# A change to a kernel

A Trainium2 kernel in raw Bass. Each change is traced through the code before it is run; then its result is given, and at the end why.

## The inputs

From the reference program:

~~~python
D_MODEL = 1024
BATCH = 1
SEQ = 512
DEPTH = 1
D_MIX = D_MODEL
D_LRU = D_MIX // 2
D_CONV = D_MIX - D_LRU
LRU_HEADS = 8
LRU_HEAD_DIM = D_LRU // LRU_HEADS
LRU_CONV_WIDTH = 4
LRU_C = 8.0
LRU_A_MIN = 0.9
LRU_A_MAX = 0.999
CONV_GROUPS = 8
CONV_GROUP_DIM = D_CONV // CONV_GROUPS
CONF_KERNEL = 31
PEER_HEADS = 8
PEER_N_KEYS = 128
PEER_N_EXPERTS = PEER_N_KEYS ** 2
PEER_D_QUERY = 256
PEER_HALF = PEER_D_QUERY // 2
PEER_TOPK = 16
PEER_BLOCK = 128
EPS = 1e-6
DEPTH_2 = 2
N_A_LAYERS = DEPTH_2 // 2
N_B_LAYERS = DEPTH_2 - N_A_LAYERS
MEM_TOKENS = 256
D_FF = 2816
HEAD_DIM = 64
MEM_HEADS = 4
MEM_WIDTH = MEM_HEADS * HEAD_DIM
MLSTM_HEADS = 4
MLSTM_HEAD_DIM = 192
MLSTM_WIDTH = MLSTM_HEADS * MLSTM_HEAD_DIM
MLSTM_CHUNK = 128
CONV_WIDTH = 4
DILATED_GROUPS = ((128, 1), (512, 4), (2048, 16))
HEADS_PER_GROUP = 4
N_DIL_HEADS = HEADS_PER_GROUP * len(DILATED_GROUPS)
DIL_WIDTH = N_DIL_HEADS * HEAD_DIM
A_IN_WIDTH = 4 * MLSTM_WIDTH + 2 * MLSTM_HEADS + MEM_WIDTH
def setup_inputs(seed=0):
    out = dict(first_inputs(seed))
    for name, value in second_inputs(seed + 1).items():
        if name != "x":
            out[name + "_2"] = value
    return out
def setup_inputs(seed=0):
    import zlib
    import numpy as np
    out = dict(_drawn_inputs(seed))
    spreads = {}
    factors = {'lru_b_rg': 6.167,
     'lru_b_ig': 5.49,
     'beta_lru': 3.066,
     'beta_conv': 2.846,
     'ffn1_norm_2': 4.884,
     'ffn2_norm_2': 5.554,
     'mix_norm_2': 4.38,
     'mem_norm_2': 8.0,
     'mem_q_norm_2': 8.0,
     'mem_k_norm_2': 8.0,
     'a_h_norm_2': 5.69,
     'b_q_norm_2': 8.0,
     'kv_norm_2': 8.0,
     'kv_k_norm_2': 8.0,
     'rel_bias_2': 3.005}
    for name, (base, spread) in spreads.items():
        noise = np.random.default_rng([zlib.crc32(name.encode()), seed]).standard_normal(out[name].shape)
        drawn = base * np.exp(spread * noise) if base else spread * noise
        out[name] = __import__('jax').numpy.asarray(drawn.astype(out[name].dtype))
    for name, factor in factors.items():
        out[name] = (out[name] * factor).astype(out[name].dtype)
    return out
~~~

## The kernel

This version passes the check below. Parts that the changes do not touch are left out, as marked.

~~~python
from contextlib import ExitStack
import concourse.bass as bass
import numpy as np
# ... lines 4 to 9 stand in the diff
AX = mybir.AxisListType.X
P = 128
T = 512
D = 1024
DC = D // P
TT = T // P
EPS = 1e-6
NEG = -1e30
LRU_C4 = 4
LRU_TAPS, LRU_LEFT = 4, 2
CONF_TAPS, CONF_LEFT = 31, 15
HEADS, KEYS, TOPK = 8, 128, 16
HP = 2 * HEADS
EXPERT_GROUP = 8
EXPERT_GROUPS = KEYS // EXPERT_GROUP
FF = 2816
FC = FF // P
MEM_T, MEM_HEADS, HD = 256, 4, 64
LAYERS = 2
ATT_SCALE = HD ** -0.5
# ... lines 30 to 39 left out
SLOTS = 4
PANEL = DC * P
PARTS = 2
VEC = {}
def _vec_columns():
    at = 0
    for name, n in (("mix_g", 8), ("ffn_g", 8), ("final_g", 8), ("ffn1_g", 16), ("ffn2_g", 16),
# ... lines 47 to 51 left out
        VEC[name] = at
        at += n
    return at
# ... lines 55 to 58 left out
class Machine:
    def __init__(self, nc, ctx):
        self.nc, self.ctx = nc, ctx
# ... lines 62 to 71 left out
        self.bank = [ctx.enter_context(nc.psum_tensor(f"bank{b}", [P, T], FP)) for b in range(8)]
# ... lines 73 to 84 left out
        self.vector_order = Order(self.sem("vector_order"))
        self.scalar_order = Order(self.sem("scalar_order"))
    def tensor(self, name, *dims, dt=FP, ctx=None):
        return (ctx or self.ctx).enter_context(self.nc.sbuf_tensor(name, [P, *dims], dt))
    def sem(self, name):
        if name not in self.sems:
            self.sems[name] = self.ctx.enter_context(self.nc.semaphore(name))
            self.reached[name] = 0
        return self.sems[name]
    def v(self, name, column=0):
        at = VEC[name] + column
        return self.vec[:, at:at + 1]
class Space:
    def __init__(self, m, ctx, name, floats):
        self.m, self.floats, self.at = m, floats, 0
        m.spaces += 1
        self.region = m.tensor(f"{name}_space{m.spaces}", floats, ctx=ctx)
    def cut(self, at, *dims):
        n = int(np.prod(dims))
        assert at + n <= self.floats, (at, dims)
        flat = self.region[:, at:at + n]
        if len(dims) == 1:
            return flat
        if len(dims) == 2:
            return flat.rearrange("p (a b) -> p a b", a=dims[0])
        return flat.rearrange("p (a b c) -> p a b c", a=dims[0], b=dims[1])
    def take(self, *dims):
        view = self.cut(self.at, *dims)
        self.at += int(np.prod(dims))
        return view
class Scratch:
    def __init__(self, space, at):
        self.space, self.at = space, at
    def cut(self, at, *dims):
        return self.space.cut(self.at + at, *dims)
class Count:
    def __init__(self, m, name, total):
        self.sem, self.base = m.sem(name), m.reached[name] if name in m.reached else 0
# ... lines 123 to 125 left out
        self.sem, self.n = sem, 0
    def step(self, eng, ins):
        ins.then_inc(self.sem, 1)
        self.n += 1
        eng.wait_ge(self.sem, self.n)
# ... lines 131 to 134 left out
def panel(dram, j, width=None, column=0):
    return dram[bass.ds(j, 1), :, column:column + (width or PANEL)].rearrange("o p n -> p (o n)")
# ... lines 137 to 139 left out
def split_high(m, act, p, s, width=PANEL):
# ... lines 141 to 143 left out
    m.nc.scalar.activation(m.w_hi[:, s % PARTS, 0:width], m.ring[:, s, 0:width], ACT.Copy).then_inc(m.high, 1)
# ... lines 145 to 149 left out
def split_low(m, pool, n, widths=(PANEL,)):
    first = m.panels
    body = len(widths) * SLOTS if len(widths) > 1 else SLOTS
    with pool.Fori(0, n // body) as i:
        for k in range(body):
            s, width = k % SLOTS, widths[k % len(widths)]
            pool.wait_ge(m.high, i * body + (first + k + 1))
            m.nc.gpsimd.tensor_tensor(m.w_lo[:, s % PARTS, 0:width], m.ring[:, s, 0:width],
                                      m.w_hi[:, s % PARTS, 0:width].bitcast(FP), ALU.subtract).then_inc(m.low, 1)
# ... lines 159 to 164 left out
        ins = m.nc.tensor.matmul(out, w_lo, hi(c), start=False, stop=(last and c == chunks - 1))
# ... lines 166 to 170 left out
def weight_panels(m, sp, dram, n, ahead):
    if n > SLOTS:
        with sp.Fori(1, n // SLOTS) as i:
# ... lines 174 to 177 left out
def panel_products(m, pe, n):
    first, fill0 = m.panels, m.fills // SLOTS
    with pe.Fori(0, n // SLOTS) as i:
# ... lines 181 to 184 left out
def add_squares(m, dve, c):
    x = m.x[:, c, :]
    sq = m.sum if c == 0 else m.square[:, c % 2, :]
    m.vector_order.step(dve, m.nc.vector.tensor_tensor(sq[:, :] if c == 0 else sq, x, x, ALU.mult))
    if c:
        m.vector_order.step(dve, m.nc.vector.tensor_tensor(m.sum[:, :], m.sum[:, :], sq, ALU.add))
def start(m, io, ahead):
# ... lines 192 to 194 left out
    with nc.Block() as block:
        @block.sync
        def _(sp):
# ... lines 198 to 201 left out
            sp.sem_inc(m.low, SLOTS)
# ... lines 203 to 212 left out
        def _(pe):
            pe.sem_inc(m.used, PARTS)
            pe.sem_inc(m.hidden, 2)
            for b in range(SLOTS):
                pe.sem_inc(m.bank_free[b], 1)
# ... lines 218 to 220 left out
def rms(m, src, dst, gain, chunks, width, scratch=None, residual=False):
# ... lines 222 to 229 left out
    with ExitStack() as ctx:
        space = scratch or Space(m, ctx, "norm", 10 * width)
        sq, out = space.cut(0, 4, width), space.cut(0, 8, width)
        root, inv = space.cut(8 * width, width), space.cut(9 * width, width)
        with nc.Block() as block:
# ... lines 235 to 263 left out
            def _(dve):
                dve.wait_ge(rooted.sem, rooted.base + 1)
                m.vector_order.step(dve, nc.vector.reciprocal(inv, root))
# ... lines 267 to 272 left out
                elif residual:
                    dve.wait_ge(high.sem, high.base + 2)
                    m.vector_order.step(dve, nc.vector.tensor_tensor(m.sum[:, :], out[:, 0, :], out[:, 1, :], ALU.add))
                    for c in range(2, chunks):
                        dve.wait_ge(high.sem, high.base + c + 1)
                        m.vector_order.step(dve, nc.vector.tensor_tensor(m.sum[:, :], m.sum[:, :], out[:, c, :], ALU.add))
    if callable(dst) and not residual:
        m.reached["norm_high"] -= chunks
def input_high(m, act, chunks, value, dst, scaled, high):
    for c in range(chunks):
        act.wait_ge(scaled.sem, scaled.base + c + 1)
        m.nc.scalar.activation(m.n_hi[:, dst + c, :], value(c), ACT.Copy).then_inc(high.sem, 1)
def input_low(m, eng, ops, chunks, value, dst, high):
    for c in chunks:
        eng.wait_ge(high.sem, high.base + c + 1)
        ops.tensor_tensor(m.n_lo[:, dst + c, :], value(c), m.n_hi[:, dst + c, :].bitcast(FP), ALU.subtract)
def norm_x(m, name, column=0, dst=0):
    rms(m, lambda c: m.x[:, c, :], dst, lambda c: m.v(name, column + c), DC, T, residual=True)
def linear_add(m, dram, ahead):
    nc = m.nc
    first, turn0 = m.panels, m.panels // SLOTS
    with nc.Block() as block:
# ... lines 295 to 308 left out
        def _(dve):
            for c in range(DC):
                dve.wait_ge(m.used, used_count(first + c))
                m.vector_order.step(dve, nc.vector.tensor_tensor(m.x[:, c, :], m.x[:, c, :], m.bank[c % 4][:, :], ALU.add))
                dve.sem_inc(m.bank_free[c % 4], 1)
# ... lines 314 to 316 left out
def hybrid_mixer(m, io, ahead):
    with ExitStack() as ctx:
        space = Space(m, ctx, "hybrid", 29904)
# ... lines 320 to 323 left out
def hybrid_branches(m, io, space, ahead):
    nc = m.nc
    C4 = LRU_C4
    take = space.take
# ... lines 328 to 358 left out
    with nc.Block() as block:
# ... lines 360 to 392 left out
        def _(act):
# ... lines 394 to 396 left out
            kinds = [(x_pad, ACT.Copy, LRU_LEFT), (g_gelu, ACT.Gelu_apprx_tanh, 0), (glu_pad, ACT.Copy, CONF_LEFT),
                     (b_sig, ACT.Sigmoid, 0)]
            for j in range(4 * C4):
# ... lines 400 to 404 left out
                act.sem_inc(m.bank_free[j % 4], 1)
                act.sem_inc(in_evac, 1)
# ... lines 407 to 427 left out
        def _(dve):
            order = m.vector_order
# ... lines 430 to 504 left out
    with nc.Block() as block:
# ... lines 506 to 515 left out
        def _(dve):
# ... lines 517 to 520 left out
            for c in range(C4):
                dve.wait_ge(rooted, c + 1)
                m.vector_order.step(dve, nc.vector.reciprocal(std[:, c, :], std[:, c, :]))
                nc.vector.tensor_tensor(std[:, c, :], std[:, c, :], conv[:, c, :], ALU.mult).then_inc(scaled, 1)
        @block.scalar
        def _(act):
            for c in range(C4):
                act.wait_ge(centred, c + 1)
                nc.scalar.activation(sq[:, c, :], conv[:, c, :], ACT.Square).then_inc(squared, 1)
            for c in range(C4):
                act.wait_ge(summed, c + 1)
                nc.scalar.activation(std[:, c, :], m.bank[4 + c][:, :], ACT.Sqrt, bias=m.eps, scale=1.0 / HD)\
                  .then_inc(rooted, 1)
            for c in range(C4):
                act.wait_ge(scaled, c + 1)
                nc.scalar.activation(conv[:, c, :], std[:, c, :], ACT.Silu, bias=V("conf_nb", c),
                                     scale=V("conf_g", c))
    return inv, conv
ROUTE_GROUPS = 5
SPREAD_GROUPS = 4
# ... lines 541 to 546 stand in the diff
    split_next(m, act, turn, s)
    act.wait_ge(m.used, turn * SLOTS + used_count(s))
    act.wait_ge(stored[s], turn * 16 + 16 * (1 - u_turn))
    m.nc.scalar.activation(buffers[:, s, :], m.bank[s][:, :], ACT.Gelu_apprx_tanh).then_inc(activated, 1)
    act.wait_ge(activated, turn * SLOTS + (s + 1 - u_turn * SLOTS))
    act.sem_inc(m.bank_free[s], 1)
def route(m, io, found):
    nc = m.nc
    first = m.panels
    u_first = first + HP
    U = ROUTE_GROUPS * EXPERT_GROUP
    side = m.sem("route_keys_loaded")
    q_ready = m.sem("route_q_ready")
    s_done = m.sem("route_scores_done")
    s_evac = m.sem("route_scores_evacuated")
    activated = m.sem("parked_activated")
    stored = [m.sem(f"parked_stored{s}") for s in range(SLOTS)]
    NEVER = -3.0e38
    with ExitStack() as ctx:
        space = Space(m, ctx, "route", 28000)
        take = space.take
        q = take(HP, T)
        keys = take(HP, KEYS)
        s = take(TT * HP, KEYS)
        s2 = take(HP, KEYS)
        cand = take(HEADS, TOPK * TOPK)
# ... lines 573 to 577 left out
        ts = take(HEADS, TOPK)
        pos = take(HEADS, TOPK).bitcast(U32)
        part = take(2, HEADS * TOPK).bitcast(U32)
        partf = take(2, HEADS * TOPK)
        buffers = take(SLOTS, T)
        with nc.Block() as block:
            @block.sync
            def _(sp):
                sp.dma_start(keys, io["keys"]).then_inc(side, 16)
                weight_panels(m, sp, io["w_q"], HP, panels_ahead(io["experts"]))
                with sp.Fori(0, U // SLOTS) as i:
                    for k in range(SLOTS):
                        load_panel(m, sp, i * SLOTS + (u_first + SLOTS + k), k, panel(io["experts"], i * SLOTS + SLOTS + k))
                        sp.wait_ge(activated, i * SLOTS + k + 1)
                        sp.dma_start(panel(io["parked"], i * SLOTS + k, T), buffers[:, k, :]).then_inc(stored[k], 16)
                sp.wait_ge(side, 16)
            @block.gpsimd
            def _(pool):
                for k in range(SLOTS):
                    pool.sem_inc(stored[k], 16)
                split_low(m, pool, HP + U)
            @block.tensor
            def _(pe):
# ... lines 601 to 603 left out
                for k in range(4 * TT):
# ... lines 605 to 607 left out
                    for j in range(4 * b, 4 * b + 4):
                        ins = nc.tensor.matmul(m.bank[4 + b][:, (j % 4) * P:(j % 4 + 1) * P],
                                               q[:, j, t * P:(t + 1) * P], keys[:, j, :], start=(j % 4 == 0),
                                               stop=(j % 4 == 3), skip_group_check=True)
# ... lines 612 to 616 left out
            def _(act):
                for j in range(HP):
                    split_next(m, act, first // SLOTS + j // SLOTS, j % SLOTS)
                    act.wait_ge(m.used, used_count(first + j))
                    m.scalar_order.step(act, nc.scalar.activation(q[:, j, :], m.bank[j % 4][:, :], ACT.Copy))
                    act.sem_inc(m.bank_free[j % 4], 1)
                    act.sem_inc(q_ready, 1)
                for k in range(4 * TT):
                    act.wait_ge(s_done, k + 1)
                    nc.scalar.activation(s[:, 4 * k:4 * k + 4, :].rearrange("p a b -> p (a b)"),
                                         m.bank[4 + k % 4][:, :], ACT.Copy).then_inc(s_evac, 1)
                with act.Fori(0, U // SLOTS) as i:
                    for k in range(SLOTS):
                        activate(m, act, buffers, i + u_first // SLOTS, k, u_first // SLOTS, activated, stored)
            @block.vector
            def _(dve):
                order, vec = m.vector_order, nc.vector
                count16 = m.const[:, COUNT:COUNT + TOPK]
                for t in range(TT):
# ... lines 636 to 650 left out
                    order.step(dve, vec.tensor_tensor(
                        cand.rearrange("p h (a b) -> p h a b", a=TOPK),
                        halves[:, :, 0, :].unsqueeze(3).to_broadcast([P, HEADS, TOPK, TOPK]),
                        halves[:, :, 1, :].unsqueeze(2).to_broadcast([P, HEADS, TOPK, TOPK]), ALU.add))
                    vec.tensor_copy(idxf, idx)
                    for h in range(HEADS):
                        ins = vec.max(ts[:, h, 0:8], cand[:, h, :])
                    order.step(dve, ins)
                    for h in range(HEADS):
# ... lines 660 to 662 left out
                    for h in range(HEADS):
                        ins = vec.max(ts[:, h, 8:16], cand2[:, h, :])
                    order.step(dve, ins)
                    for h in range(HEADS):
                        vec.max_index(pos[:, h, 8:16], ts[:, h, 8:16], cand2[:, h, :])
                    base = found[:, t, :]
                    order.step(dve, vec.tensor_tensor(base[:, 2 * P:3 * P].rearrange("p (h k) -> p h k", h=HEADS), ts,
                                                      ts[:, :, 0:1].to_broadcast([P, HEADS, TOPK]), ALU.subtract))
                    flat = pos.rearrange("p h k -> p (h k)")
                    vec.tensor_scalar(part[:, 0, :], flat, 4, None, ALU.logical_shift_right)
                    order.step(dve, vec.tensor_scalar(part[:, 1, :], flat, TOPK - 1, None, ALU.bitwise_and))
                    order.step(dve, vec.tensor_copy(partf, part))
                    index = idxf.rearrange("p (h w) k -> p h w k", w=2)
                    hots = hot.rearrange("p (h k) a -> p h k a", h=HEADS)
                    for w in range(2):
                        order.step(dve, vec.tensor_tensor(
                            hot, partf[:, w, :].unsqueeze(2).to_broadcast([P, HEADS * TOPK, TOPK]),
                            count16.unsqueeze(1).to_broadcast([P, HEADS * TOPK, TOPK]), ALU.is_equal))
                        order.step(dve, vec.tensor_tensor(
                            hots, hots, index[:, :, w, :].unsqueeze(2).to_broadcast([P, HEADS, TOPK, TOPK]), ALU.mult))
                        order.step(dve, vec.tensor_reduce(base[:, w * P:(w + 1) * P], hot, AX, ALU.add))
    m.panels += HP + U
    m.fills += HP + U
def spread_gates(m, io, found):
    nc = m.nc
    first, turn0, fill0 = m.panels, m.panels // SLOTS, m.fills // SLOTS
    U0 = ROUTE_GROUPS * EXPERT_GROUP
# ... lines 690 to 695 stand in the diff
    rows_ready = m.sem("spread_rows_ready")
    done = m.sem("spread_products")
    evac = m.sem("spread_evacuated")
    gate_stored = [m.sem(f"spread_stored{h}") for h in range(2)]
    expd = m.sem("spread_exp")
# ... lines 701 to 715 stand in the diff
                dve.wait_ge(expd, 1)
                e = found[:, :, 2 * P:3 * P].rearrange("p t (h k) -> p t h k", h=HEADS)
                m.vector_order.step(dve, nc.vector.tensor_reduce(total, e, AX, ALU.add))
# ... lines 719 to 736 stand in the diff
                for h in range(2):
                    pool.sem_inc(gate_stored[h], 16)
                split_low(m, pool, U)
            @block.tensor
            def _(pe):
                pe.sem_inc(evac, BATCHES)
                pe.wait_ge(gated, 1)
                for t in range(TT):
                    for w in range(3):
# ... lines 746 to 752 stand in the diff
                        pe.wait_ge(m.bank_free[s], i + (fill0 + 1))
# ... lines 754 to 774 stand in the diff
                        act.wait_ge(gate_stored[r], i * 16 + 16)
                        for s in range(SLOTS):
# ... lines 777 to 783 stand in the diff
                                                     ACT.Copy).then_inc(evac, 1)
            @block.sync
            def _(sp):
                with sp.Fori(0, U // SLOTS // 2) as i:
                    for r in range(2):
                        for s in range(SLOTS):
                            k = r * SLOTS + s
                            load_panel(m, sp, i * (2 * SLOTS) + (first + SLOTS + k), s,
                                       panel(io["experts"], i * (2 * SLOTS) + (U0 + SLOTS + k)))
                            sp.wait_ge(activated, i * (2 * SLOTS) + (U0 + k + 1))
                            sp.dma_start(panel(io["parked"], i * (2 * SLOTS) + (U0 + k), T), buffers[:, s, :])\
                              .then_inc(stored[s], 16)
                        sp.wait_ge(evac, i * (2 * SLOTS * BATCHES) + (r + 1) * SLOTS * BATCHES + BATCHES)
                        sp.dma_start(G[:, :, bass.ds(i * 2 + r, 1), :].rearrange("p g o n -> p (g o) n"),
                                     stage[r].rearrange("p (g j) t -> p g (j t)", g=EXPERT_GROUPS))\
                          .then_inc(gate_stored[r], 16)
                for s in range(SLOTS):
                    sp.wait_ge(stored[s], 16 + 16 * (U0 + U) // SLOTS)
                for r in range(2):
# ... lines 803 to 805 left out
def parked_experts(m, io):
# ... lines 807 to 809 left out
    U0 = (PARKED - LATE_GROUPS) * E
    u_first, u_turn = m.panels, (m.panels - U0) // SLOTS
    first, turn0, fill0 = m.panels + U, (m.panels + U) // SLOTS, (m.fills + U) // SLOTS
    N = PARKED * E
    activated = m.sem("parked_activated")
    stored = [m.sem(f"parked_stored{s}") for s in range(SLOTS)]
# ... lines 816 to 819 left out
    with ExitStack() as ctx:
        space = Space(m, ctx, "parked", 2 * E * T + (2 + SLOTS) * T)
        gates = space.take(T // SPREAD_T, E * SPREAD_T)
        value = space.take(E, T)
        tmp = space.take(2, T)
        buffers = space.take(SLOTS, T)
        hi = [m.tensor(f"parked_high{h}", E, T, dt=FR, ctx=ctx) for h in range(2)]
        lo = [m.tensor(f"parked_low{h}", E, T, dt=FR, ctx=ctx) for h in range(2)]
        by_token = gates.rearrange("p n (j t) -> p n j t", j=E)
        def gate(dve, g, h, c):
            nc.vector.tensor_tensor(tmp[:, c % 2, :].rearrange("p (n t) -> p n t", t=SPREAD_T),
                                    value[:, c, :].rearrange("p (n t) -> p n t", t=SPREAD_T),
# ... lines 832 to 835 left out
            nc.vector.tensor_tensor(lo[h][:, c, :], tmp[:, c % 2, :], hi[h][:, c, :].bitcast(FP), ALU.subtract)\
              .then_inc(gated, 1)
        with nc.Block() as block:
            @block.sync
            def _(sp):
                def fetch(g):
                    sp.wait_ge(gated, g * E + E)
                    sp.dma_start(gates, io["gates"][bass.ds(g, 1)].rearrange("o p n t -> p (o n) t")).then_inc(fetched, 16)
                    sp.dma_start(value, io["parked"][bass.ds(g * E, E)].rearrange("a p t -> p a t")).then_inc(fetched, 16)
# ... lines 845 to 848 left out
                for k in range(U):
                    load_panel(m, sp, u_first + SLOTS + k, k % SLOTS, panel(io["experts"], U0 + SLOTS + k))
                    sp.wait_ge(activated, U0 + k + 1)
                    sp.dma_start(panel(io["parked"], U0 + k, T), buffers[:, k % SLOTS, :]).then_inc(stored[k % SLOTS], 16)
                for s in range(SLOTS):
                    sp.wait_ge(stored[s], 16 + 16 * (U0 + U) // SLOTS)
                with sp.Fori(0, PARKED - 1) as g:
# ... lines 856 to 862 left out
            def _(act):
                for k in range(U):
                    activate(m, act, buffers, (u_first + k) // SLOTS, k % SLOTS, u_turn, activated, stored)
                with act.Fori(0, PARKED) as g:
# ... lines 867 to 869 left out
            def _(pe):
# ... lines 871 to 879 left out
                with pe.Fori(0, PARKED // 2) as i:
# ... lines 881 to 883 left out
            def _(dve):
# ... lines 885 to 888 left out
                dve.sem_inc(gated, E)
# ... lines 890 to 897 left out
                with dve.Fori(0, PARKED // 2 - 1) as i:
# ... lines 899 to 905 left out
def experts(m, io, ahead):
# ... lines 907 to 917 left out
    with ExitStack() as ctx:
        space = Space(m, ctx, "experts", E * T + (SLOTS + 2) * T)
        gates = space.take(T // SPREAD_T, E * SPREAD_T)
        buffers = space.take(SLOTS, T)
        tmp = space.take(2, T)
        hi = m.tensor("expert_high", E, T, dt=FR, ctx=ctx)
        lo = m.tensor("expert_low", E, T, dt=FR, ctx=ctx)
        by_token = gates.rearrange("p n (j t) -> p n j t", j=E)
        with nc.Block() as block:
            @block.sync
            def _(sp):
                def fetch(g):
                    sp.wait_ge(gated, g * E + E)
                    sp.dma_start(gates, io["gates"][bass.ds(g + PARKED, 1)].rearrange("o p n t -> p (o n) t"))\
                      .then_inc(fetched, 16)
                with sp.Fori(0, GROUPS - 1) as g:
# ... lines 934 to 950 left out
            def _(pe):
                with pe.Fori(0, GROUPS) as g:
# ... lines 953 to 965 left out
            def _(act):
                with act.Fori(0, GROUPS) as g:
                    for k in range(2 * E):
                        s = k % SLOTS
                        split_next(m, act, g * ROUND + (turn0 + k // SLOTS), s)
                        if k < E:
# ... lines 972 to 976 left out
                            act.sem_inc(m.bank_free[s], 1)
            @block.vector
            def _(dve):
                def group(g, last):
                    dve.wait_ge(fetched, g * 16 + 16)
                    dve.wait_ge(m.used, g * (2 * E) + used_count(first - 1))
                    for c in range(E):
                        dve.wait_ge(activated, g * E + (c + 1))
                        nc.vector.tensor_tensor(tmp[:, c % 2, :].rearrange("p (n t) -> p n t", t=SPREAD_T),
                                                buffers[:, c % SLOTS, :].rearrange("p (n t) -> p n t", t=SPREAD_T),
# ... lines 987 to 990 left out
                        nc.vector.tensor_tensor(lo[:, c, :], tmp[:, c % 2, :], hi[:, c, :].bitcast(FP), ALU.subtract)\
                          .then_inc(gated, 1)
                    for c in range(DC):
                        dve.wait_ge(m.used, g * (2 * E) + used_count(first + E + c))
                        ins = nc.vector.tensor_tensor(m.x[:, c, :], m.x[:, c, :], m.bank[c % SLOTS][:, :], ALU.add)
                        if last:
                            m.vector_order.step(dve, ins)
                            dve.sem_inc(m.bank_free[c % SLOTS], 1)
# ... lines 999 to 1001 left out
                dve.sem_inc(gated, E)
                with dve.Fori(0, GROUPS - 1) as g:
# ... lines 1004 to 1008 left out
def turns(eng, n, unrolled):
    if unrolled:
        yield from range(n)
    else:
        with eng.Fori(0, n) as i:
            yield i
def swiglu(m, gate_w, up_w, down_w, ahead):
# ... lines 1016 to 1023 left out
    with ExitStack() as ctx:
        sg = m.square
        hi = m.tensor(f"hidden_high{run}", FC, T, dt=FR, ctx=ctx)
        lo = m.tensor(f"hidden_low{run}", FC, T, dt=FR, ctx=ctx)
        at = lambda t, f: t[:, bass.ds(f, 1), :].rearrange("p o t -> p (o t)")
        with nc.Block() as block:
            @block.sync
            def _(sp):
                with sp.Fori(1, FC // 2) as i:
# ... lines 1033 to 1047 left out
            def _(pe):
                panel_products(m, pe, 2 * FC)
                pe.wait_ge(ready.sem, ready.base + FC + 2)
                with pe.Fori(0, 2) as i:
# ... lines 1052 to 1060 left out
            def _(act):
                with act.Fori(0, FC // 2) as i:
# ... lines 1063 to 1074 left out
            def _(dve):
                with dve.Fori(0, FC // 2) as i:
                    for v in range(2):
# ... lines 1078 to 1083 left out
                        dve.sem_inc(m.bank_free[2 * v + 1], 1)
                        nc.vector.tensor_copy(at(hi, f), sg[:, v, :]).then_inc(high.sem, 1)
                        dve.wait_ge(high.sem, f + (high.base + 1))
                        nc.vector.tensor_tensor(at(lo, f), sg[:, v, :], at(hi, f).bitcast(FP), ALU.subtract)\
                          .then_inc(ready.sem, 1)
                for c in range(DC):
                    dve.wait_ge(m.used, used_count(down + 3 * c + 2))
                    x = m.x[:, c, :]
                    m.vector_order.step(dve, nc.vector.scalar_tensor_tensor(
                        out=x, in0=m.bank[c % 4][:, :], scalar=0.5, in1=x, op0=ALU.mult, op1=ALU.add))
                    dve.sem_inc(m.bank_free[c % 4], 1)
# ... lines 1095 to 1098 left out
def head_rms(m, src, dst, gain, chunks, width, scratch):
# ... lines 1100 to 1106 left out
    with nc.Block() as block:
# ... lines 1108 to 1129 left out
        def _(dve):
            for c in range(chunks):
                dve.wait_ge(rooted.sem, rooted.base + c + 1)
                m.vector_order.step(dve, nc.vector.reciprocal(root[:, c % 4, :], root[:, c % 4, :]))
                nc.vector.scalar_tensor_tensor(out=dst(c), in0=src(c), scalar=gain(c), in1=root[:, c % 4, :],
                                               op0=ALU.mult, op1=ALU.mult).then_inc(scaled.sem, 1)
def memory_keys_values(m, io, contexts):
    nc = m.nc
    kept = [Space(m, ctx, "memory", 4 * MEM_T) for ctx in reversed(contexts)][::-1]
# ... lines 1139 to 1143 left out
    done = m.sem("memory_products")
    read = m.sem("memory_read")
    with ExitStack() as own:
        scratch = Space(m, own, "memory_norm", 10 * MEM_T)
        space = Space(m, own, "memory_inputs", (1 + LAYERS) * DC * MEM_T + LAYERS * DC * 2 * MEM_HEADS * HD)
# ... lines 1149 to 1160 left out
        with nc.Block() as block:
# ... lines 1162 to 1167 left out
            def _(pe):
                for i in range(LAYERS):
# ... lines 1170 to 1172 left out
                    for j in range(4):
# ... lines 1174 to 1181 left out
                        ins.then_inc(done, 1)
            @block.scalar
            def _(act):
                for k in range(4 * LAYERS):
                    i, j = divmod(k, 4)
                    act.wait_ge(done, k + 1)
                    dst = keys[i][:, j, :] if j < 2 else values[i][:, j - 2, :]
                    nc.scalar.activation(dst, m.bank[4 + j][:, 0:MEM_T], ACT.Copy).then_inc(read, 1)
# ... lines 1190 to 1192 left out
class Head:
    def __init__(self, q, k, value, span, bias, group, chunk, off):
        self.q, self.k, self.value, self.span = q, k, value, span
        self.bias, self.group, self.chunk, self.off = bias, group, chunk, off
def memory_heads(q, memory, first_group, first_chunk):
    keys, values = memory
    heads = []
    for h in range(MEM_HEADS):
        c, off = h // 2, HD * (h % 2)
        heads.append(Head(q=lambda t, c=c, off=off: q[off:off + HD, c, t * P:(t + 1) * P],
                          k=lambda a, b, c=c, off=off: keys[off:off + HD, c, a * P:b * P],
                          value=lambda s, h=h: values[:, s, h * HD:(h + 1) * HD],
# ... lines 1205 to 1207 left out
def attention(m, heads, groups, space):
# ... lines 1209 to 1214 left out
    N = TT * H
# ... lines 1216 to 1220 left out
    turned = Count(m, "att_weights_turned", N)
# ... lines 1222 to 1229 left out
    with nc.Block() as block:
        @block.tensor
        def _(pe):
            def product(t, h):
# ... lines 1234 to 1240 left out
                for j in range(lo, hi):
                    ins = nc.tensor.matmul(out, head.value(j), pt[:, g % 4, (j - lo) * P:(j - lo + 1) * P],
# ... lines 1243 to 1245 left out
            for t in range(TT):
# ... lines 1247 to 1253 left out
                for h in range(H):
# ... lines 1255 to 1262 left out
                    ins.then_inc(turned.sem, 1)
# ... lines 1264 to 1267 left out
        def _(dve):
            order = m.vector_order
            for t in range(TT):
                for h in range(H):
# ... lines 1272 to 1275 left out
                    if t:
                        dve.wait_ge(turned.sem, turned.base + g - H + 1)
# ... lines 1278 to 1294 left out
                dve.sem_inc(top_ready.sem, 1)
# ... lines 1296 to 1306 left out
                for h in range(1, H, 2):
                    pair = (t * H + h) // 2
                    place = slice(t * P, (t + 1) * P)
                    dve.wait_ge(v_high.sem, v_high.base + pair + 1)
                    nc.vector.tensor_tensor(m.n_lo[:, heads[h].chunk, place], m.bank[6 + pair % 2][:, 0:P],
                                            m.n_hi[:, heads[h].chunk, place].bitcast(FP), ALU.subtract)\
                      .then_inc(v_read.sem, 1)
        @block.scalar
        def _(act):
            def values(act, t, h):
                pair = (t * H + h) // 2
                act.wait_ge(v_done.sem, v_done.base + pair + 1)
                nc.scalar.activation(m.n_hi[:, heads[h].chunk, t * P:(t + 1) * P], m.bank[6 + pair % 2][:, 0:P],
                                     ACT.Copy).then_inc(v_high.sem, 1)
            for t in range(TT):
# ... lines 1322 to 1328 left out
                for h in range(H):
                    head, g = heads[h], t * H + h
                    lo, hi = head.span(t)
                    act.wait_ge(turned.sem, turned.base + g + 1)
                    nc.scalar.activation(pt[:, g % 4, 0:(hi - lo) * P], m.bank[4 + g % 2][:, 0:(hi - lo) * P], ACT.Copy)\
# ... lines 1334 to 1340 left out
def turn_values(m, pe, act, values_t, values, chunks, turned, read):
    for j in range(chunks):
        bank = m.bank[4 + j % 4]
        if pe:
# ... lines 1345 to 1349 left out
            ins.then_inc(turned, 1)
        else:
            act.wait_ge(turned, j + 1)
            m.nc.scalar.activation(values[:, :, j * P:(j + 1) * P], bank[:, :].rearrange("p (t a) -> p t a", t=TT),
                                   ACT.Copy).then_inc(read, 1)
def mlstm_layer(m, io, memory, ahead):
    with ExitStack() as ctx:
        norm_x(m, "mix2_g", 0)
        mlstm_cell(m, io, memory, Space(m, ctx, "mlstm", 27888), panels_ahead(io["a_w_out"]))
    linear_add(m, io["a_w_out"], ahead)
def mlstm_cell(m, io, memory, space, ahead):
    nc = m.nc
    take = space.take
# ... lines 1363 to 1390 left out
    R = ML_HEADS
    i_row, f_row, l_row, one_row, b_row, c_row, m_row, g_row = (rows[0:R, j, :] for j in range(8))
    with nc.Block() as block:
# ... lines 1394 to 1407 left out
        def _(act):
            order = m.scalar_order
            for j in range(IN):
# ... lines 1411 to 1428 left out
                act.sem_inc(m.bank_free[j % 4], 1)
                act.sem_inc(evac, 1)
# ... lines 1431 to 1466 left out
    spread = m.sem("ml_rows_spread")
# ... lines 1468 to 1479 left out
    with nc.Block() as block:
        @block.tensor
        def _(pe):
# ... lines 1483 to 1486 left out
            for h in range(ML_HEADS):
                if h:
                    pe.wait_ge(celled, h)
                nc.tensor.matmul(NUM[0][:, :], sel(h), m_row, start=True, stop=True).then_inc(spread, 1)
# ... lines 1491 to 1509 left out
        def _(act):
            act.wait_ge(cols, 1)
            m.scalar_order.step(act, nc.scalar.activation(ccol.rearrange("p s h -> p (s h)"), COLS[:, 0:TT * R], ACT.Copy))
            act.sem_inc(cols, 1)
# ... lines 1514 to 1524 left out
        def _(dve):
            order, vec = m.vector_order, nc.vector
            for h in range(ML_HEADS):
                dve.wait_ge(spread, h + 1)
                order.step(dve, vec.tensor_scalar(neg_m, NUM[0][:, :], -1.0, None, ALU.mult))
                vec.tensor_tensor(diag, neg_m.rearrange("p (s t) -> p s t", s=TT),
                                  mask.unsqueeze(1).to_broadcast([P, TT, P]), ALU.add).then_inc(negated, 1)
# ... lines 1532 to 1587 left out
    space.at = values_at
    attention(m, memory_heads(qm, memory, 0, C), MEM_HEADS, space)
def shared_keys_values(m, io, ahead, ctx):
    nc = m.nc
    K6 = DIL_W // P
    N = 2 * K6
# ... lines 1594 to 1599 left out
    with ExitStack() as own:
        space = Space(m, own, "kv", 8 * T)
        values_t = space.cut(0, K6, T)
        with nc.Block() as block:
# ... lines 1604 to 1615 left out
            def _(act):
                for j in range(N):
# ... lines 1618 to 1621 left out
                    act.sem_inc(m.bank_free[j % 4], 1)
                    act.sem_inc(evac, 1)
# ... lines 1624 to 1631 left out
        space = Space(m, ctx, "dilated", (DC + DIL_HEADS) * T + (DIL_HEADS + MEM_HEADS) * T + 4 * T + 64)
        dilated_attention(m, io, shared, memory, space, panels_ahead(io["b_w_out"]))
    linear_add(m, io["b_w_out"], ahead)
def dilated_attention(m, io, shared, memory, space, ahead):
# ... lines 1636 to 1649 left out
    spread = m.sem("dil_bias_spread")
    scratch = io["bias_lines"]
    with nc.Block() as block:
# ... lines 1653 to 1666 left out
        def _(act):
            for j in range(2):
                act.wait_ge(line_done, j + 1)
                nc.scalar.activation(line[0:DIL_HEADS, j * TOEP // 2:(j + 1) * TOEP // 2],
                                     m.bank[4 + j][0:DIL_HEADS, 0:TOEP // 2], ACT.Copy).then_inc(line_read, 1)
            for j in range(DC):
                split_next(m, act, first // SLOTS + j // SLOTS, j % SLOTS)
                act.wait_ge(m.used, used_count(first + j))
                nc.scalar.activation(q[:, j, :], m.bank[j % 4][:, :], ACT.Copy).then_inc(m.bank_free[j % 4], 1)
        @block.gpsimd
        def _(pool):
# ... lines 1678 to 1682 left out
            for h in range(DIL_HEADS):
                pool.dma_start(bias[:, h, :], bass.AP(scratch.tensor, h * P * TOEP + P - 1, [[TOEP - 1, P], [1, T]]))\
                    .then_inc(spread, 16)
            pool.wait_ge(spread, 16 * DIL_HEADS)
# ... lines 1687 to 1691 left out
    for h in range(DIL_HEADS):
        c, off, g = h // 2, HD * (h % 2), h // DIL_PER_GROUP
        span = (lambda t: (max(t - 1, 0), t + 1)) if g == 0 else (lambda t: (0, t + 1))
        heads.append(Head(
            q=lambda t, c=c, off=off: q[off:off + HD, c, t * P:(t + 1) * P],
            k=lambda a, b, c=c, off=off: keys[off:off + HD, c, a * P:b * P],
            value=lambda s, h=h: values[:, s, h * HD:(h + 1) * HD], span=span,
# ... lines 1699 to 1702 left out
def store(m, io):
    stored = m.sem("result_stored")
    with m.nc.Block() as block:
        @block.sync
        def _(sp):
            sp.dma_start(io["out"], m.x[:, :, :]).then_inc(stored, 16)
            sp.wait_ge(stored, 16)
# ... lines 1710 to 1864 left out
~~~

## The check

Each version is built for the chip and then run in the instruction-level simulator with its race detector on. The run must end, and the outputs must be finite and agree with the reference within bounds. A version can fail by a data race, a semaphore race, a deadlock, NaN or inf, wrong values, a read of memory that it has not written, or a refusal by the build. The simulator fills memory that was never written with NaN and refuses most reads of bytes that still belong to an earlier tile. The race detector takes semaphore waits and drains, with what follows from them, as order. Queue order serves between TensorE's matmuls and transposes, except in the row-tile case below; on another engine it does not order a compute instruction's write after an earlier compute instruction's read, whatever the distance. It also counts as data races, when nothing orders them, two engines on one PSUM bank and 32-partition quadrant, reads included; two matmuls from different row tiles of one tiling mode into one bank and quadrant; and two Pool instructions in which different Q7 cores both read or both write the same 16 partitions, the cores being counted from each operand's start partition. A wait on an engine's compute instruction covers its earlier compute instructions. Most reads of SBUF or PSUM bytes last written under another tensor's name are refused, padding included.

## Change 1, to the kernel above

~~~diff
--- before.py
+++ after.py
@@ -4,6 +4,7 @@
 from concourse import mybir
 FP = mybir.dt.float32
 FR = mybir.dt.float32r
+BF = mybir.dt.bfloat16
 U32 = mybir.dt.uint32
 ALU = mybir.AluOpType
 ACT = mybir.ActivationFunctionType
@@ -541,6 +542,7 @@
 LATE_GROUPS = 1
 PARKED = ROUTE_GROUPS + SPREAD_GROUPS + LATE_GROUPS
 SPREAD_T = 64
+GATE_PARTS = 3
 def panels_ahead(dram, at=0, widths=(PANEL,) * SLOTS):
     return [(panel(dram, at + s, w), w) for s, w in enumerate(widths)]
 def activate(m, act, buffers, turn, s, u_turn, activated, stored):
@@ -690,6 +692,7 @@
     U = SPREAD_GROUPS * EXPERT_GROUP
     BATCH = 4
     BATCHES = 4
+    PAIR = 2
     assert U * BATCH * BATCHES == T and SPREAD_T == SLOTS * BATCH * BATCHES
     activated = m.sem("parked_activated")
     stored = [m.sem(f"parked_stored{s}") for s in range(SLOTS)]
@@ -701,15 +704,28 @@
     gated = m.sem("spread_softmax")
     turned = m.sem("spread_turned")
     gt_ready = m.sem("spread_turned_read")
+    hot_ready = m.sem("spread_hot_ready")
     count = m.const[:, COUNT:COUNT + P]
     G = io["gates"].rearrange("g p t n -> p g t n")
     with ExitStack() as ctx:
-        space = Space(m, ctx, "spread", 2 * KEYS * SPREAD_T + 4 * BATCH * P + 3 * T + SLOTS * T + TT * HEADS)
+        space = Space(m, ctx, "spread", 2 * KEYS * SPREAD_T + 2 * T + SLOTS * T + TT * HEADS)
         stage = [space.take(KEYS, SPREAD_T) for h in range(2)]
-        rows2, rows1 = space.take(2, BATCH * P), space.take(2, BATCH * P)
-        gt = space.take(3, T)
+        rest = space.take(2, T)
         buffers = space.take(SLOTS, T)
         total = space.take(TT, HEADS)
+        keys16 = m.tensor("spread_keys", BATCH, P, dt=BF, ctx=ctx)
+        index16 = m.tensor("spread_indices", 2, T, dt=BF, ctx=ctx)
+        gate16 = m.tensor("spread_gate_parts", GATE_PARTS, T, dt=BF, ctx=ctx)
+        hot2 = m.tensor("spread_hot2", 2, PAIR * BATCH * P, dt=BF, ctx=ctx)
+        hot1 = m.tensor("spread_hot1", 2, PAIR * BATCH * P, dt=BF, ctx=ctx)
+        rows1 = m.tensor("spread_rows1", 2, GATE_PARTS, PAIR * BATCH * P, dt=BF, ctx=ctx)
+        keys_by_token = keys16.rearrange("p t a -> p (t a)").rearrange("p (a t) -> p a t", t=BATCH)
+        every_key = keys_by_token.unsqueeze(1).to_broadcast([P, PAIR, KEYS, BATCH])
+        def by_block(flat):
+            return flat.rearrange("p (b a t) -> p b a t", b=PAIR, t=BATCH)
+        def tokens(row, at):
+            return row[:, bass.ds(at, PAIR * BATCH)].rearrange("p (b t) -> p b t", b=PAIR).unsqueeze(2)\
+                .to_broadcast([P, PAIR, KEYS, BATCH])
         with nc.Block() as block:
             @block.vector
             def _(dve):
@@ -719,18 +735,33 @@
                 m.vector_order.step(dve, nc.vector.reciprocal(total, total))
                 nc.vector.tensor_tensor(e, e, total.unsqueeze(3).to_broadcast([P, TT, HEADS, TOPK]), ALU.mult)\
                   .then_inc(gated, 1)
-                dve.sem_inc(done, 2)
-                dve.wait_ge(gt_ready, 1)
-                with dve.Fori(0, T // BATCH // 2) as i:
+                m.vector_order.step(dve, nc.vector.tensor_copy(
+                    keys_by_token, count.unsqueeze(2).to_broadcast([P, KEYS, BATCH])))
+                dve.sem_inc(done, 2 * PAIR)
+                dve.wait_ge(turned, 1)
+                value = m.bank[6][:, :]
+                for k in range(GATE_PARTS):
+                    m.vector_order.step(dve, nc.vector.tensor_copy(gate16[:, k, :], value))
+                    if k < GATE_PARTS - 1:
+                        m.vector_order.step(dve, nc.vector.tensor_tensor(rest[:, k, :], value, gate16[:, k, :],
+                                                                         ALU.subtract))
+                        value = rest[:, k, :]
+                dve.sem_inc(gt_ready, 1)
+                dve.wait_ge(gt_ready, 2)
+                for s in range(SLOTS):
+                    dve.wait_ge(stored[s], 16 + 16 * U0 // SLOTS)
+                with dve.Fori(0, T // BATCH // PAIR // 2) as i:
                     for h in range(2):
-                        dve.wait_ge(done, i * 2 + h + 1)
-                        for u in range(BATCH):
-                            t = i * (2 * BATCH) + (h * BATCH + u)
-                            nc.vector.tensor_scalar(rows2[:, h, u * P:(u + 1) * P], count,
-                                                    gt[:, 1, bass.ds(t, 1)], None, ALU.is_equal)
-                            ins = nc.vector.tensor_scalar(rows1[:, h, u * P:(u + 1) * P], count,
-                                                          gt[:, 0, bass.ds(t, 1)], gt[:, 2, bass.ds(t, 1)],
-                                                          ALU.is_equal, ALU.mult)
+                        t0 = i * (2 * PAIR * BATCH) + h * PAIR * BATCH
+                        dve.wait_ge(done, i * (2 * PAIR) + (h + 1) * PAIR)
+                        nc.vector.tensor_tensor(by_block(hot2[:, h, :]), tokens(index16[:, 1, :], t0), every_key,
+                                                ALU.is_equal)
+                        nc.vector.tensor_tensor(by_block(hot1[:, h, :]), tokens(index16[:, 0, :], t0), every_key,
+                                                ALU.is_equal).then_inc(hot_ready, 1)
+                        dve.wait_ge(hot_ready, i * 2 + h + 1)
+                        for k in range(GATE_PARTS):
+                            ins = nc.vector.tensor_tensor(by_block(rows1[:, h, k, :]), by_block(hot1[:, h, :]),
+                                                          tokens(gate16[:, k, :], t0), ALU.mult)
                         ins.then_inc(rows_ready, 1)
             @block.gpsimd
             def _(pool):
@@ -746,7 +777,7 @@
                         ins = nc.tensor.transpose(m.bank[4 + w][:, t * P:(t + 1) * P],
                                                   found[:, t, w * P:(w + 1) * P], m.const[:, IDENT:IDENT + P])
                 ins.then_inc(turned, 1)
-                pe.wait_ge(gt_ready, 1)
+                pe.wait_ge(gt_ready, 2)
                 with pe.Fori(0, U // SLOTS) as i:
                     for s in range(SLOTS):
                         pe.wait_ge(m.low, i * SLOTS + low_count(first + s))
@@ -754,21 +785,26 @@
                         part_products(m, m.bank[s][:, :], s, DC, n_hi(m), n_lo(m), True, True).then_inc(m.used, 1)
                         for b in range(BATCHES):
                             k = s * BATCHES + b
-                            pe.wait_ge(rows_ready, i * (SLOTS * BATCHES) + k + 1)
+                            h, place = b // PAIR, b % PAIR
+                            if place == 0:
+                                pe.wait_ge(rows_ready, i * (SLOTS * BATCHES // PAIR) + k // PAIR + 1)
                             pe.wait_ge(evac, i * (SLOTS * BATCHES) + k + 1)
                             for u in range(BATCH):
-                                ins = nc.tensor.matmul(m.bank[4 + b][:, u * P:(u + 1) * P],
-                                                       rows2[:, b % 2, u * P:(u + 1) * P],
-                                                       rows1[:, b % 2, u * P:(u + 1) * P], start=(u == 0),
-                                                       stop=(u == BATCH - 1), skip_group_check=True)
+                                for j in range(GATE_PARTS):
+                                    ins = nc.tensor.matmul(m.bank[4 + b][:, u * P:(u + 1) * P],
+                                                           by_block(hot2[:, h, :])[:, place, :, u],
+                                                           by_block(rows1[:, h, j, :])[:, place, :, u],
+                                                           start=(u == 0 and j == 0),
+                                                           stop=(u == BATCH - 1 and j == GATE_PARTS - 1),
+                                                           skip_group_check=True)
                             ins.then_inc(done, 1)
             @block.scalar
             def _(act):
                 e = found[:, :, 2 * P:3 * P]
                 nc.scalar.activation(e, e, ACT.Exp).then_inc(expd, 1)
                 act.wait_ge(turned, 1)
-                for w in range(3):
-                    ins = nc.scalar.activation(gt[:, w, :], m.bank[4 + w][:, :], ACT.Copy)
+                for w in range(2):
+                    ins = nc.scalar.activation(index16[:, w, :], m.bank[4 + w][:, :], ACT.Copy)
                 ins.then_inc(gt_ready, 1)
                 with act.Fori(0, U // SLOTS // 2) as i:
                     for r in range(2):
@@ -777,7 +813,7 @@
                             activate(m, act, buffers, i * 2 + (turn0 + r), s, turn0 - U0 // SLOTS, activated, stored)
                             for b in range(BATCHES):
                                 k = s * BATCHES + b
-                                act.wait_ge(done, i * (2 * SLOTS * BATCHES) + (r * SLOTS * BATCHES + k + 3))
+                                act.wait_ge(done, i * (2 * SLOTS * BATCHES) + (r * SLOTS * BATCHES + k + 2 * PAIR + 1))
                                 out = stage[r][:, :, k * BATCH:(k + 1) * BATCH]
                                 nc.scalar.activation(out.rearrange("p a t -> p t a"),
                                                      m.bank[4 + b][:, :].rearrange("p (t a) -> p t a", t=BATCH),
~~~

### Trace

1. Hunks in order.
 - Header: adds the alias `BF`.
 - Constants: `GATE_PARTS = 3`.
 - `spread_gates`: `PAIR = 2`.
 - Storage: new semaphore `hot_ready`. The space loses `rows2`, `rows1` and `gt` and gains `rest`. Six bf16 tensors appear: `keys16`, `index16`, `gate16`, `hot2`, `hot1`, `rows1`.
 - Vector: builds `keys16`, splits bank 6 into three bf16 parts, raises `gt_ready`, waits on `stored`, builds pairs of batches. `done` is seeded with 4.
 - Tensor: waits `gt_ready` 2, waits `rows_ready` once per pair, issues three matmuls per token into banks 4 to 7.
 - Scalar: copies banks 4 and 5 only, into `index16`; the `done` target moves from `k + 3` to `k + 5`.

2. Space and overlay. The new space is 16384 + 1024 + 2048 + 32 = 19488 floats, 77952 bytes. Laid end to end from there, `keys16` ends at 78976, `index16` at 81024, `gate16` at 84096, `hot2` at 88192, `hot1` at 92288 and `rows1` at 104576. The route space was 112000 bytes, so capacity is not the issue if both start at the same base.
 Can a new tensor cover route's `buffers`, whose stores route does not await? Up to `cand` route takes 22528 floats; `ts`, `pos`, `part` and `partf` add 768 before `buffers`, plus unprinted takes. So `buffers` starts at byte 93184 or later. `rows1` may overlap it.
 The line `dve.wait_ge(stored[s], 16 + 16 * U0 // SLOTS)` precedes every write of `rows1`. With U0 = 40 it asks 176: 16 from Pool plus ten stores of 16 per slot. The tensors written before that wait end at 84096, below the route buffers.

3. Can other increments meet 176? The next store in slot s follows `activated`, and `activate` waits `turn * 16 + 16 * (1 - u_turn)`. With `u_turn = turn0 - 10` the first spread turn gives 176. The later store cannot start until the ten have fully landed, so partial increments of two stores never mix. The Trainium skill warns of that mixing in its DMA page; here the wait excludes it. Nothing in the vector block is needed to reach 176, so no cycle arises.

4. Preparation on Vector. `keys16` is written through `p (a t)`, 128 × 4 = 512 elements, all of it, and the step waits for it. Then `dve.wait_ge(turned, 1)` follows the last transpose.
 `gate16[:, 0]` is copied from bank 6; `rest[:, 0]` takes bank 6 minus it, one PSUM input only. Part 1 and `rest[:, 1]` follow from `rest[:, 0]`, and part 2 from `rest[:, 1]`. Each instruction is a `vector_order.step`, so same-engine reads are covered by semaphore waits. Three 8-bit significands hold a 24-bit gate, and `rest` has exactly the two rows used.

5. Banks during preparation. Scalar reads banks 4 and 5, Vector reads bank 6; a same-bank read pair would collide, but these banks differ. Does Tensor overwrite early? It waits `gt_ready` 2: one from Scalar's second copy, one from Vector after its last step has completed. Only two increments exist in the printed code, so 2 needs both. Vector also waits for 2 before reading `index16`.

6. Shapes in the pair loop. `t0 = i * 16 + h * 8`. Last trip i = 31, h = 1 gives 504, and `bass.ds(504, 8)` ends at 512. All operands are [P, 2, 128, 4], three free dimensions, as the passing `cand` addition uses. `hot2[:, h]` has 1024 elements, fully written. Indices 0 to 127 are exact in bf16. Inputs are SBUF starting at partition 0, so the quadrant hang rule is not met. `keys16.rearrange` is called on the tensor itself rather than a slice; the printed helper slices first, and the builder's method is not shown, though reshaping a tensor this way is ordinary usage.

7. Buffer reuse by `done`. Pair p = 2i + h waits 2p + 2, less the seed of 4: 2p − 2 batches, so pairs through p − 2 are finished. Trips: p = 0 asks 2 and p = 1 asks 4, both met by the seed; p = 2 asks 6, so batches 0 and 1 are complete; p = 63 asks 128, batches 0 to 123 complete, which is pair 61. The half `h` was last used by p − 2, so Tensor's reads of `hot2` and `rows1` are over.
 Are Vector's own reads of `hot1` also ordered before its rewrite? Vector's queue order would not do. The third product of pair p − 2 raises `rows_ready`; Tensor waits on it before the batches whose `done` Vector awaits. That chain closes it.

8. Inside a pair, `hot1` raises `hot_ready`, and `dve.wait_ge(hot_ready, i * 2 + h + 1)` comes before the three products. First trip 1, then 2; last 64. `hot2` is earlier on the same engine and so covered. `rows_ready` rides on the third product, covering all parts and `hot2` for Tensor.

9. Tensor counts. Batch n = 16i + k. `place == 0` waits `i * 8 + k // 2 + 1`. For i = 0: b = 0 asks 1, b = 2 asks 2; s = 1, b = 0 asks 3 with h = 0, which matches pair 2. Last: i = 7, k = 14 asks 56 + 7 + 1 = 64, equal to Vector's 32 × 2 increments. `place` 1 runs after its pair's wait on the same engine.

10. Accumulation. `start` is set at u = 0, j = 0 only. The Trainium skill's PSUM page states that this clears bits over the whole bank and that a later matmul without it overwrites where the bit is clear. So u = 1, j = 0 overwrites its own 128 columns and j = 1, 2 add. No second start occurs within the batch. Both operands are bf16, [P, 128] with step 4, a plain element step along the partition; a column step of 4 is within what that skill lists even for fast weight load. `hot2` comes from index 1 and `rows1` from index 0 times gate, as before.

11. Scalar evacuation waits n + 5: seed 4 plus batch n complete. Tensor's `evac` wait is unchanged: n + 1 with seed 4 leaves batch n − 4 of the same bank evacuated. Last: 224 + 127 − 111 is not the right sum. Corrected: i = 3, r = 1, k = 15 gives 96 + 16 + 15 + 5 = 132 = 128 + 4, exactly the total.

12. Progress. Batch 0 needs `rows_ready` 1, which needs `gt_ready` 2, `stored` 176 and the seed. Pair 2 needs batches 0 and 1, which need no evacuation beyond the seed of `evac`. Batch 4 needs evacuation of batch 0, which Scalar performs after `done` 5. No circle forms. Numerically each product is 0, or a gate part exactly, and sums are in fp32.

13. Weighing. The riskiest new access is `rows1` laid over route's store buffers, closed by the four `stored` waits at 176; next is the rewrite of `hot1`, closed through `rows_ready` and `done`. What remains is builder acceptance of the bf16 views, for which no printed rule points to refusal. The forecast is that the version passes.

Verdict before the run: it passes the check (chance of passing: 86 in 100).

### Result

The version passed the check. It also gave the right result on a Trainium2 chip.

## Why change 1 passed

A near version failed with a data race:

~~~text
RaceCondition: Single-core race (core 0)
WRITE(spread_rows1) without proper synchronization with prior op READ(route_space4) that updates parked_stored0 to 176, but this WRITE only waited on parked_stored0 >= 160. The prior op is SDMA packets on HWDGE queue of SP (qSPDynamicHW) engines 0,1,2,3,4,5,6,7,8,9,10,11,12,13,14,15 (#125 on engine 0).
[cut]
~~~

From that version to this one:

~~~diff
--- before.py
+++ after.py
@@ -718,5 +718,5 @@
         gate16 = m.tensor("spread_gate_parts", GATE_PARTS, T, dt=BF, ctx=ctx)
         hot2 = m.tensor("spread_hot2", 2, PAIR * BATCH * P, dt=BF, ctx=ctx)
-        hot1 = m.tensor("spread_hot1", PAIR * BATCH * P, dt=BF, ctx=ctx)
+        hot1 = m.tensor("spread_hot1", 2, PAIR * BATCH * P, dt=BF, ctx=ctx)
         rows1 = m.tensor("spread_rows1", 2, GATE_PARTS, PAIR * BATCH * P, dt=BF, ctx=ctx)
         keys_by_token = keys16.rearrange("p t a -> p (t a)").rearrange("p (a t) -> p a t", t=BATCH)
@@ -749,4 +749,6 @@
                 dve.sem_inc(gt_ready, 1)
                 dve.wait_ge(gt_ready, 2)
+                for s in range(SLOTS):
+                    dve.wait_ge(stored[s], 16 + 16 * U0 // SLOTS)
                 with dve.Fori(0, T // BATCH // PAIR // 2) as i:
                     for h in range(2):
@@ -755,9 +757,9 @@
                         nc.vector.tensor_tensor(by_block(hot2[:, h, :]), tokens(index16[:, 1, :], t0), every_key,
                                                 ALU.is_equal)
-                        nc.vector.tensor_tensor(by_block(hot1[:, :]), tokens(index16[:, 0, :], t0), every_key,
+                        nc.vector.tensor_tensor(by_block(hot1[:, h, :]), tokens(index16[:, 0, :], t0), every_key,
                                                 ALU.is_equal).then_inc(hot_ready, 1)
                         dve.wait_ge(hot_ready, i * 2 + h + 1)
                         for k in range(GATE_PARTS):
-                            ins = nc.vector.tensor_tensor(by_block(rows1[:, h, k, :]), by_block(hot1[:, :]),
+                            ins = nc.vector.tensor_tensor(by_block(rows1[:, h, k, :]), by_block(hot1[:, h, :]),
                                                           tokens(gate16[:, k, :], t0), ALU.mult)
                         ins.then_inc(rows_ready, 1)
~~~

The likeliest break was `rows1` landing on route's `buffers`, from which SP's stores into `io["parked"]` may still be reading when `spread_gates` begins; the route block ends without waiting for the last of them in each slot. The lines that hold are `for s in range(SLOTS):` / `dve.wait_ge(stored[s], 16 + 16 * U0 // SLOTS)`: 16 + 16 * 40 // 4 = 176, Pool's 16 plus ten stores per slot, before the first write of `rows1`.

The near version lacked these lines. Its message names that pair: WRITE(spread_rows1) against a READ(route_space4) that takes `parked_stored0` to 176, with only 160 awaited. 160 is what route's last `activate` waits for (9 * 16 + 16), one store short. The rule comes from the message and the code: an engine's write over a DMA's source must be ordered after that DMA's completion, here by a wait for its full semaphore count. The Trainium skill's DMA page agrees that only the full 16 means completion.

The doubled `hot1` guards another hazard, which the message does not name. With one copy, the next pair's rewrite followed the last products' reads by Vector queue order alone, since `done` covers only pair p − 2. That alone is likely a race; not run separately.

The trace in hindsight. The forecast was right. Steps 2 and 3 decided it: `rows1` was placed against route's `buffers` and the 176 wait was found and recounted; step 7 closed the rewrite of `hot1`. No step that the forecast rests on proved false, but step 2's "whose stores route does not await" is too wide: route's `activate` awaits all but the last store of each slot. Step 2 rested on left-out takes and a common base, hence "may overlap"; the near version's message confirms that `rows1` overlies the route space in that version's layout. Step 6's doubt about `keys16.rearrange`, and step 13's about acceptance of the bf16 views, are settled by the pass. The chip run, right as well, supports the result on hardware.

To carry over. When a change moves scratch into new tensors that may reuse an earlier phase's memory, check that the first writer is ordered after every DMA still reading it, as by a wait for its full count; for a buffer rewritten by its own reader's engine, find the semaphore chain or the drain, not queue order.
